# A change to a kernel

A Trainium2 kernel in Tile. Each change is traced through the code before it is run; then its result is given, and at the end why.

## The inputs

From the reference program:

~~~python
D_MODEL = 1024
BATCH = 1
SEQ = 512
DEPTH = 2
CHUNK = 64
N_EVEN = (DEPTH + 1) // 2
N_ODD = DEPTH // 2
EPS = 1e-6
POOL_WIDTH = D_MODEL // 2
POOL_WINDOWS = (2, 4, 8, 16)
POOL_N_GROUPS = len(POOL_WINDOWS)
POOL_GROUP = POOL_WIDTH // POOL_N_GROUPS
ATT_HEAD_DIM = 64
ATT_HEADS = (D_MODEL // 2) // ATT_HEAD_DIM
ATT_WIDTH = ATT_HEADS * ATT_HEAD_DIM
ATT_PREV_CHUNKS = 8
REL_CLIP = 256
MIX_IN = POOL_WIDTH + 3 * ATT_WIDTH
MIX_OUT = POOL_WIDTH + ATT_WIDTH
SSM_EXPAND = 2
SSM_D_INNER = SSM_EXPAND * D_MODEL
SSM_HEAD_DIM = 64
SSM_HEADS = SSM_D_INNER // SSM_HEAD_DIM
SSM_GROUPS = 8
SSM_HEADS_PER_GROUP = SSM_HEADS // SSM_GROUPS
SSM_D_STATE = 128
SSM_D_CONV = 4
SSM_CONV_DIM = SSM_D_INNER + 2 * SSM_GROUPS * SSM_D_STATE
SSM_IN = SSM_D_INNER + SSM_CONV_DIM + SSM_HEADS
DT_MIN = 0.001
DT_MAX = 0.1
MOE_GROUPS = 4
MOE_EXPERTS_PER_GROUP = 8
MOE_EXPERTS = MOE_GROUPS * MOE_EXPERTS_PER_GROUP
MOE_TOP_K = 2
MOE_D_FF = D_MODEL // 8
N_EVEN_2 = (DEPTH + 1) // 2
def setup_inputs(seed=0):
    out = dict(first_inputs(seed))
    for name, value in second_inputs(seed + 1).items():
        if name != "x":
            out[name + "_2"] = value
    return out
def setup_inputs(seed=0):
    import zlib
    import numpy as np
    out = dict(_drawn_inputs(seed))
    spreads = {}
    factors = {'pool_scale': 3.438,
     'rel_bias': 4.537,
     'ssm_conv_b': 5.634,
     'ssm_norm_w': 2.728,
     'moe_b_group': 6.864,
     'moe_b_expert': 6.677,
     'ev_q_norm_2': 8.0,
     'ev_k_norm_2': 8.0,
     'ev_v_norm_2': 3.865,
     'od_a_re_2': 64.0,
     'od_log_dt_2': 18.171,
     'od_b_re_2': 29.136,
     'od_b_im_2': 28.168,
     'od_c_re_2': 29.672,
     'od_c_im_2': 29.168,
     'ffn_conv_b_2': 3.437,
     'od_a_im_2': 6.325}
    for name, (base, spread) in spreads.items():
        noise = np.random.default_rng([zlib.crc32(name.encode()), seed]).standard_normal(out[name].shape)
        drawn = base * np.exp(spread * noise) if base else spread * noise
        out[name] = __import__('jax').numpy.asarray(drawn.astype(out[name].dtype))
    for name, factor in factors.items():
        out[name] = (out[name] * factor).astype(out[name].dtype)
    return out
~~~

## The kernel

This version passes the check below. Parts that the changes do not touch are left out, as marked.

~~~python
import math
from contextlib import ExitStack
import numpy as np
import concourse.bass as bass
import concourse.tile as tile
from concourse import mybir
F32 = mybir.dt.float32
F32R = mybir.dt.float32r
I32 = mybir.dt.int32
AF = mybir.ActivationFunctionType
ALU = mybir.AluOpType
PSUM = bass.MemoryType.PSUM
DRAM = bass.MemoryType.DRAM
ADD, MUL, SUB, MAX, MIN = ALU.add, ALU.mult, ALU.subtract, ALU.max, ALU.min
T = 512
EPS = 1e-6
CAP = 128
MOE_W = 4
ENG = [mybir.EngineType.PE, mybir.EngineType.DVE, mybir.EngineType.Activation, mybir.EngineType.Pool]
def _pack(w):
    k, n = w.shape
    return np.ascontiguousarray(
        w.reshape(k // 128, 128, n // 128, 128).transpose(2, 1, 0, 3)).reshape(n // 128, 128, k)
def _pack_tail(w):
    k, n = w.shape
    return np.ascontiguousarray(w.reshape(k // 128, 128, n).transpose(1, 0, 2)).reshape(128, k // 128 * n)
def _col(v):
    return v.reshape(-1, 128).T
def _padcol(v):
    return np.concatenate([v.reshape(-1, 1), np.zeros((128 - v.size, 1), np.float32)])
_COLS = {}
def layout(i):
# ... lines 33 to 35 left out
    at = 0
    def col(name, m):
        nonlocal at
        _COLS[name] = (at, m.shape[1])
        at += m.shape[1]
        cols.append(m)
# ... lines 42 to 61 left out
    col("qg", np.tile(f["ev_q_norm_2"][0], 2).reshape(128, 1))
    col("kg", np.tile(f["ev_k_norm_2"][0], 2).reshape(128, 1))
# ... lines 64 to 95 left out
    def pair(v):
        return v.reshape((32, 2, 64) + v.shape[2:]).transpose((1, 2, 0) + tuple(range(3, v.ndim + 1)))
# ... lines 98 to 106 left out
def build(tc, A, out, dbg=None, upto=None, cap=CAP):
    with ExitStack() as ctx:
        _build(ctx, tc, A, out, dbg or {}, upto, cap)
def _build(ctx, tc, A, out, dbg, upto, cap):
    nc = tc.nc
    V, S, G, PE = nc.vector, nc.scalar, nc.gpsimd, nc.tensor
    def pool(stack, name, **kw):
        return stack.enter_context(tc.tile_pool(name=name, bufs=1, reuse_waits="tile", **kw))
# ... lines 115 to 119 left out
    def tl(p, shape, tag, bufs=1, dt=F32):
        return p.tile(list(shape), dt, name=tag, tag=tag, bufs=bufs)
    def f_(tag="f", bufs=8, n=T):
        return tl(fp, [128, n], tag, bufs)
    phase = {}
    def ps_(tag="ps", bufs=3):
        return tl(pp if tag in ("ps", "pm") else phase["px"], [128, T], tag, bufs)
    def dump(name, aps):
        if name in dbg:
            for c, ap in enumerate(aps):
                nc.sync.dma_start(dbg[name][c], ap)
    cols = tl(cp, A["cols"].shape, "cols")
    nc.scalar.dma_start(cols, A["cols"])
    def C(name, j=0, n=1):
        o = _COLS[name][0]
        return cols[:, o + j:o + j + n]
# ... lines 136 to 141 left out
    G.iota(jp, pattern=[[1, 128]], base=0, channel_multiplier=-1)
    ident = tl(cp, [128, 128], "ident")
    V.tensor_scalar(ident, jp, 0.0, None, op0=ALU.is_equal)
    before = tl(cp, [128, 128], "before")
    V.tensor_scalar(before, jp, 0.0, None, op0=ALU.is_gt)
# ... lines 147 to 163 left out
    def split(src, hi, lo, scale=None):
        if scale is None:
            S.activation(hi, src, AF.Copy)
            V.tensor_tensor(lo, src, hi.bitcast(F32), op=SUB)
        else:
            S.activation(hi, src, AF.Copy, scale=scale)
            V.scalar_tensor_tensor(lo, src, scale, hi.bitcast(F32), op0=MUL, op1=SUB)
    def hl(p, bufs, src=None, scale=None):
        hi = tl(p, [128, T], "hi", bufs, F32R)
        lo = tl(p, [128, T], "lo", bufs, F32R)
        if src is not None:
            split(src, hi, lo, scale)
        return hi, lo
    def wload(src, n, parts=1):
        w = tl(wp, [128, 1024], "w", 3)
        nc.sync.dma_start(w[:, :n] if parts == 1 else w[:, :n].rearrange("p (a k) -> p a k", a=parts), src)
        wh = tl(wp, [128, 1024], "wh", 2, F32R)
        wl = tl(wp, [128, 1024], "wl", 2, F32R)
        split(w[:, :n], wh[:, :n], wl[:, :n])
        return wh, wl
    first = []
    def ahead(*srcs):
        first.extend(wload(*s) for s in srcs)
    def lin(src, acts, m=128, ps=None):
# ... lines 188 to 191 left out
        while k < nk:
            n = min(8, nk - k)
            wh, wl = first.pop(0) if first else wload(src[:, k * m:(k + n) * m], n * m)
            for j in range(n):
                h, l = acts[k + j]
                a, b = wh[:, j * m:(j + 1) * m], wl[:, j * m:(j + 1) * m]
                last = k + j == nk - 1
                PE.matmul(ps[:m], a, h, start=(k + j == 0), stop=False)
                PE.matmul(ps[:m], a, l, start=False, stop=False)
                PE.matmul(ps[:m], b, h, start=False, stop=last)
            k += n
        return ps
    def newton(v, n, tag):
        i = tl(fp, [128, n], tag + "i", 2, I32)
        V.tensor_scalar(i, v.bitcast(I32), 1, None, op0=ALU.logical_shift_right)
        y = tl(fp, [128, n], tag + "y", 2)
        V.tensor_scalar(y.bitcast(I32), i, -1.0, float(0x5f3759df), op0=MUL, op1=ADD)
        t = tl(fp, [128, n], tag + "t", 2)
        for _ in range(3):
            V.tensor_tensor(t, y, y, op=MUL)
            V.scalar_tensor_tensor(t, t, -0.5, v, op0=MUL, op1=MUL)
            V.scalar_tensor_tensor(y, t, 1.5, y, op0=ADD, op1=MUL)
        return y
    def sumsq(srcs, scale=None):
        acc = f_("acc", 1)
        for c, x in enumerate(srcs):
# ... lines 218 to 222 left out
            if c:
                V.tensor_tensor(acc, acc, q, op=ADD)
        st = ps_("pm", 2)
        for i in range(4):
            PE.matmul(st[:, i:i + 1], acc[:, i * 128:(i + 1) * 128], ones[:, 0:1], start=True, stop=True)
        return st
    def rstd_of(st, n=1024.0, eps=EPS, w=4, tag="rs"):
        v = tl(fp, [128, w], tag + "v", 2)
        V.tensor_scalar(v, st[:, :w], 1.0 / n, eps, op0=MUL, op1=ADD)
        return newton(v, w, tag)
    def bcast(y, tag="rb", bufs=1, p_=None):
        p = ps_("pm", 2)
        for i in range(4):
            PE.transpose(p[:, i * 128:(i + 1) * 128], y[:, i:i + 1].to_broadcast([128, 128]), ident)
        if tag is None:
            return p
        r = tl(p_ or fp, [128, T], tag, bufs)
        S.activation(r, p, AF.Copy)
        return r
    cact = tl(cp, [128, 8], "cact")
    S.activation(cact, C("c", 0, 8), AF.Silu)
    mods = [tl(cp, [128, 48], f"mod{l}") for l in range(2)]
    def modulate(l, seg, st):
        o = slice(seg * 8, seg * 8 + 8)
        V.tensor_tensor(mods[l][:, o], st[:, :8], C(f"ada_b{l}", seg * 8, 8), op=ADD)
        if seg in (1, 4):
            n = C(f"n1_{l}", 0, 8) if seg == 1 else C(f"n2_{l}", 0, 8)
            V.scalar_tensor_tensor(mods[l][:, o], mods[l][:, o], 1.0, n, op0=ADD, op1=MUL)
    def ada(l, seg, eng, p, bufs=2, lag=0):
# ... lines 252 to 263 left out
        for _ in range(lag):
            yield
        st = ps_("pm", 2)
        for j in range(8):
            PE.matmul(st[:, j:j + 1], acc[:, j * 128:(j + 1) * 128], ones[:, 0:1], start=True, stop=True)
        modulate(l, seg, st)
        yield
    def ada_now(l, seg, p):
# ... lines 272 to 279 left out
        rs = f_()
        S.activation(rs, r, AF.Copy)
        st = ps_("pm", 2)
        for j in range(4):
            PE.matmul(st[:, j:j + 5:4], rs[:, j * 128:(j + 1) * 128], sel, start=True, stop=True)
        modulate(l, seg, st)
    def chain(*gens):
        for g in gens:
            yield from g
    def step(g, n=1):
        for _ in range(n):
            next(g, None)
    def drain(g):
        for _ in g:
            pass
    def mod(l, seg, c):
        return mods[l][:, seg * 8 + c:seg * 8 + c + 1]
    def norm_mod(l, p, bufs, rb=None):
        if rb is None:
            rb = bcast(rstd_of(sumsq(xs)))
        acts = []
        for c in range(8):
            t = f_()
            V.scalar_tensor_tensor(t, xs[c], mod(l, 1, c), rb, op0=MUL, op1=MUL)
            h, lo = hl(p, bufs)
            S.activation(h, t, AF.Identity, bias=mod(l, 0, c))
            V.scalar_tensor_tensor(lo, t, mod(l, 0, c), h.bitcast(F32), op0=ADD, op1=SUB)
            acts.append((h, lo))
        return acts
    def residual(l, seg, c, ps):
        V.scalar_tensor_tensor(xs[c], ps, mod(l, seg, c), xs[c], op0=MUL, op1=ADD)
    def v_rows(vT, vt, c):
        p = ps_("pm", 2)
        for j in range(4):
            PE.transpose(p[:, j * 128:(j + 1) * 128], vT[:, j * 128:(j + 1) * 128], ident)
        V.tensor_copy(vt[:, :, c * 128:(c + 1) * 128], p.rearrange("p (j f) -> p j f", j=4))
    def attend(ap, c, qT, kT, vt, biases, o):
        def values(i, pts):
            for j in range(i + 1):
                for h in range(2):
                    f = (2 * c + h) * 64
                    PE.matmul(o[64 * h:64 * h + 64, i * 128:(i + 1) * 128], vt[:, j, f:f + 64],
                              pts[h][:, j * 128:(j + 1) * 128], start=(j == 0), stop=(j == i))
        late = None
        for i in range(4):
            w = 128 * (i + 1)
            pts = []
            for h in range(2):
                pb = 64 * h
                sp = ps_("pa", 2)
                PE.matmul(sp[:, :w], qT[pb:pb + 64, i * 128:w], kT[pb:pb + 64, :w], start=True, stop=True)
                s = tl(ap, [128, T], "S", 2)
                m = tl(ap, [128, 4], "m", 6)
# ... lines 333 to 340 left out
                V.tensor_scalar(s[:, :w], s[:, :w], m[:, 3:4], None, op0=MUL)
                tp = ps_("pm", 2)
                for j in range(i + 1):
                    PE.transpose(tp[:, j * 128:(j + 1) * 128], s[:, j * 128:(j + 1) * 128], ident)
                pt = tl(ap, [128, T], "PT", 4)
                S.activation(pt[:, :w], tp[:, :w], AF.Copy)
                pts.append(pt)
            if late:
# ... lines 349 to 351 left out
    def mixer0(rb):
        with ExitStack() as st:
# ... lines 354 to 366 left out
            def pooled(g):
                ps = ps_()
                PE.matmul(ps, pw[:, g], ys[g], start=True, stop=True)
                mixed[g] = hl(op, 12, ps, C("psc", g))
            for g in range(4):
                w = 2 << g
                u = f_()
                S.activation(u, lin(A["w_mi"][g], acts), AF.Copy)
                cur = u
                for e in range(g + 1):
# ... lines 377 to 391 left out
            for c in range(4):
# ... lines 393 to 396 left out
                q = tl(ap, [128, T], "q", 2)
                S.activation(q, lq, AF.Copy, scale=0.125)
                k = tl(ap, [128, T], "k", 2)
                S.activation(k, lin(A["w_mi"][8 + c], acts), AF.Copy)
                v = f_()
                S.activation(v, lin(A["w_mi"][12 + c], acts), AF.Copy)
                v_rows(v, vt, c)
                o = ps_("po", 1)
# ... lines 405 to 423 left out
    desc = tl(cp, [128, 8], "desc")
    G.iota(desc, pattern=[[-1, 8]], base=8, channel_multiplier=0, allow_small_or_imprecise_dtypes=True)
    io = tl(cp, [128, 128], "io")
    G.iota(io, pattern=[[1, 128]], base=0, channel_multiplier=0, allow_small_or_imprecise_dtypes=True)
    tok = tl(cp, [128, 4], "tok")
    G.iota(tok, pattern=[[128, 4]], base=0, channel_multiplier=1, allow_small_or_imprecise_dtypes=True)
    srows = tl(dp, [512, 1024], "srows")
    srows2 = tl(dp, [1024, 1024], "srows2")
    pp_d = tl(dp, [2, 8, 128, T], "pp_d")
    def ple_proj(l, p):
# ... lines 434 to 440 left out
        for n in range(8):
# ... lines 442 to 444 left out
            t = f_()
            S.activation(t, lin(A[f"w_pp{l}"][n], acts), AF.Copy, scale=0.5)
            nc.sync.dma_start(pp_d[l, n], t)
            yield
    def moe(l, mp):
        with ExitStack() as st:
# ... lines 451 to 471 left out
            lT = tl(ep, [128, T], "lT")
            S.activation(lT, lp, AF.Copy)
            lq = ps_("pm", 2)
            for i in range(4):
                PE.matmul(lq[:, i * 36:(i + 1) * 36], lT[:, i * 128:(i + 1) * 128], fold, start=True, stop=True)
            lg = tl(ep, [128, 4, 36], "lg")
            V.tensor_tensor(lg, lq[:, :144].rearrange("p (i e) -> p i e", i=4),
                            br[:, None, :].to_broadcast([128, 4, 36]), op=ADD)
            def b3(a, n):
                return a[:, :, None].to_broadcast([128, 4, n])
            def first_max(v, n, tag):
                m = tl(ep, [128, 4], tag + "m")
                V.tensor_reduce(m, v, axis=mybir.AxisListType.X, op=MAX)
                o = tl(ep, [128, 4, n], tag + "o")
                V.tensor_tensor(o, v, b3(m, n), op=ALU.is_ge)
                d = desc[:, 8 - n:][:, None, :].to_broadcast([128, 4, n])
                V.tensor_tensor(o, o, d, op=MUL)
                k = tl(ep, [128, 4], tag + "k")
                V.tensor_reduce(k, o, axis=mybir.AxisListType.X, op=MAX)
                V.tensor_tensor(o, o, b3(k, n), op=ALU.is_equal)
                return m, o
# ... lines 493 to 519 left out
            rp = ps_("pa", 2)
            PE.matmul(rp[:, 0:128], before, both.rearrange("p i e -> p (i e)"), start=True, stop=False)
            for i in range(3):
                n = 3 - i
                PE.matmul(rp[:, 32 * (i + 1):128].rearrange("p (n e) -> p n e", n=n), ones,
                          both[:, i:i + 1, :].to_broadcast([128, n, 32]), start=False, stop=(i == 2))
            off = tl(ep, [128, 32], "off")
            V.tensor_tensor_scan(off, ones[:, 0:32], cn[:, 0:32], 0.0, op0=MUL, op1=ADD)
# ... lines 528 to 551 left out
            for i in range(4):
                for q in range(2):
                    p = ps_("pm", 2)
                    for c in range(4):
                        PE.transpose(p[:, c * 128:(c + 1) * 128], h2[4 * q + c][:, i * 128:(i + 1) * 128], ident)
                    S.activation(hr[i][:, q * 512:(q + 1) * 512], p, AF.Copy)
                nc.sync.dma_start(srows[i * 128:(i + 1) * 128], hr[i])
            ti = tl(ep, [128, 8], "ti", 1, I32)
# ... lines 560 to 563 left out
            P = tl(ep, [128, 8, 128], "hh", 2, F32R).bitcast(F32)
            V.tensor_tensor(P, io[:, None, :].to_broadcast([128, 8, 128]), pf[:, :, None].to_broadcast([128, 8, 128]),
                            op=ALU.is_equal)
            Q = tl(ep, [128, 2, 4, 8], "Q")
# ... lines 568 to 579 left out
            for t in range(8):
                g = yr[t]
                G.indirect_dma_start(out=g, out_offset=None, in_=srows,
                                     in_offset=bass.IndirectOffsetOnAxis(ap=at[:, t:t + 1], axis=0),
                                     bounds_check=511, oob_is_err=False)
                for q in range(2):
                    p = ps_("pm", 2)
                    for c in range(4):
                        PE.transpose(p[:, c * 128:(c + 1) * 128], g[:, (4 * q + c) * 128:(4 * q + c + 1) * 128], ident)
                    o = hT[:, 4 * q:4 * q + 4, t * 128:(t + 1) * 128]
                    pv = p.rearrange("p (c t) -> p c t", c=4)
                    if q:
                        S.activation(o, pv, AF.Copy)
                    else:
                        V.tensor_copy(o, pv)
# ... lines 595 to 598 left out
            def weights(src):
                ws = [tl(mp, [128, 1024], "we", MOE_W) for _ in range(2)] + [tl(wp, [128, 1024], "w", 3)]
                for n in range(3):
                    nc.sync.dma_start(ws[n], src[:, n * 1024:(n + 1) * 1024])
                return ws
            def second(w2, hd, v):
                for q in range(2):
                    p = ps_()
                    for c in range(4):
                        PE.matmul(p[:, c * 128:(c + 1) * 128], w2[:, (4 * q + c) * 128:(4 * q + c + 1) * 128], hd,
                                  start=True, stop=True)
                    o = yT[q][:, :, bass.ds(v, 128)]
                    pv = p.rearrange("p (c t) -> p c t", c=4)
                    if q:
                        S.activation(o, pv, AF.Copy)
                    else:
                        V.tensor_copy(o, pv)
            def place(w, e):
                return nc.values_load(ow[0:1, w, e], engines=ENG, min_val=0, max_val=1024)
            def begin(e):
                v = place(0, slice(e, e + 1))
                ws = weights(A["w_ex"][l, e])
                hh = tl(ep, [128, 8, 128], "hh", 2, F32R)
                hl_ = tl(ep, [128, 8, 128], "hl", 2, F32R)
                win = hT[:, :, bass.ds(v, 128)]
                S.activation(hh, win, AF.Copy)
                G.tensor_tensor(hl_, win, hh.bitcast(F32), op=SUB)
                return ws, v, hh, hl_
            turn = [0]
            def halves(w):
                p, n = (ep, 1) if turn[0] % 3 == 2 else (wp, 2)
                turn[0] += 1
                wh = tl(p, [128, 1024], "wh", n, F32R)
                wl = tl(p, [128, 1024], "wl", n, F32R)
                split(w, wh, wl)
                return wh, wl
            def turned(hd):
                p = ps_("pm", 2)
                PE.transpose(p[:, 0:128], hd, ident)
                ht = tl(ep, [128, 128], "ht", 2)
                S.activation(ht, p[:, 0:128], AF.Copy)
                return ht
            late, now = None, begin(0)
# ... lines 642 to 681 left out
            for t in range(8):
                g = hr[t]
                for q in range(2):
                    p = ps_("pm", 2)
                    for c in range(4):
                        PE.transpose(p[:, c * 128:(c + 1) * 128], yT[q][:, c, t * 128:(t + 1) * 128], ident)
                    if q:
                        S.activation(g[:, 512:], p, AF.Copy)
                    else:
                        V.tensor_copy(g[:, :512], p)
                nc.sync.dma_start(srows2[t * 128:(t + 1) * 128], g)
            for i in range(4):
                for a in range(2):
                    G.indirect_dma_start(out=hr[4 * a + i], out_offset=None, in_=srows2,
                                         in_offset=bass.IndirectOffsetOnAxis(ap=pi_[:, a, i:i + 1], axis=0),
                                         bounds_check=1023, oob_is_err=False)
                S.activation(hr[i], hr[i], AF.Copy, scale=wt[:, 0, i:i + 1])
                V.scalar_tensor_tensor(hr[i], hr[4 + i], wt[:, 1, i:i + 1], hr[i], op0=MUL, op1=ADD)
            for c in range(8):
# ... lines 701 to 722 left out
    def mixer1(upto):
        with ExitStack() as st:
# ... lines 725 to 733 left out
            with ExitStack() as s2:
# ... lines 735 to 746 left out
                nc.scalar.dma_start(acs_d, acs)
                tp = ps_("pm", 2)
                for i in range(4):
                    PE.transpose(tp[:, i * 64:i * 64 + 32], dt[:, i * 128:(i + 1) * 128], ident[:32, :32])
# ... lines 751 to 757 left out
            def conv(ci, bufs):
                ps = lin(A["w_si"][16 + ci], acts)
                c = tl(ap, [128, T], "cv", bufs)
                S.activation(c, ps, AF.Identity, scale=hw[:, 3, ci:ci + 1], bias=hw[:, 4, ci:ci + 1])
                for d in (1, 2, 3):
                    V.scalar_tensor_tensor(c[:, d:], ps[:, :T - d], hw[:, 3 - d, ci:ci + 1], c[:, d:], op0=MUL, op1=ADD)
                t = f_()
                S.activation(t, c, AF.Tanh)
                V.scalar_tensor_tensor(c, t, 1.0, c, op0=ADD, op1=MUL)
                return c
# ... lines 768 to 770 left out
            for g in range(8):
# ... lines 772 to 775 left out
                X = [conv(2 * g + j, 4) for j in range(2)]
                bp = ps_("pm", 2)
                for i in range(4):
                    PE.transpose(bp[:, i * 128:(i + 1) * 128], Bt[:, i * 128:(i + 1) * 128], ident)
# ... lines 780 to 782 left out
                for i in range(4):
                    xp = ps_("pm", 2)
                    for j in range(2):
                        PE.transpose(xp[:, j * 128:(j + 1) * 128], X[j][:, i * 128:(i + 1) * 128], ident)
                    V.tensor_tensor(xd[:, i], xp[:, :256].rearrange("p (r d) -> p r d", r=4),
                                    dr[:, i, 0, 4 * g:4 * g + 4][:, :, None].to_broadcast([128, 4, 64]), op=MUL)
                last = bc.rearrange("p r (i t) -> p i r t", i=4)[:, :, :, 127]
                de = tl(ap, [128, 4, 4], "de", 2)
                V.tensor_tensor(de, last, dr[:, :, 1, 4 * g:4 * g + 4], op=SUB)
                S.activation(de, de, AF.Exp)
                dl = tl(ap, [128, 4, 4], "dl", 2)
                S.activation(dl, last, AF.Exp)
                yp = [ps_("py", 2) for _ in range(2)]
                prev = None
                for i in range(4):
                    tk = slice(i * 128, (i + 1) * 128)
                    cbp = ps_("pa", 1)
                    PE.matmul(cbp[:, :128], Bt[:, tk], Ct[:, tk], start=True, stop=True)
                    cb = tl(ap, [128, 128], "cb", 2)
                    V.tensor_tensor(cb, cbp[:, :128], upto_m, op=MUL)
                    M = tl(ap, [128, 4, 128], "M", 1)
                    for r in range(4):
                        V.tensor_scalar(M[:, r], bc[:, r, tk], dr[:, i, 1, 4 * g + r:4 * g + r + 1], 0.0,
                                        op0=SUB, op1=MIN)
                    S.activation(M, M, AF.Exp)
                    V.tensor_tensor(M, M, cb[:, None, :].to_broadcast([128, 4, 128]), op=MUL)
                    if i:
                        cs = tl(ap, [128, 4, 128], "cs", 1)
                        S.activation(cs, bc[:, :, tk], AF.Exp)
                        V.tensor_tensor(cs, cs, Ct[:, None, tk].to_broadcast([128, 4, 128]), op=MUL)
                    o = [yp[r // 2][64 * (r % 2):64 * (r % 2) + 64, tk] for r in range(4)]
                    for rr in ((0, 1), (2, 3)):
                        for r in rr:
                            PE.matmul(o[r], xd[:, i, r], M[:, r], start=True, stop=(i == 0))
                        if i:
                            for r in rr:
                                PE.matmul(o[r], prev[:, r], cs[:, r], start=False, stop=True)
                    if i < 3:
                        xe = tl(ap, [128, 4, 64], "xe", 1)
                        V.tensor_tensor(xe, xd[:, i], de[:, i][:, :, None].to_broadcast([128, 4, 64]), op=MUL)
                        sp = ps_("pa", 1)
                        PE.matmul(sp[:, :256], Br[:, i], xe.rearrange("p r d -> p (r d)"), start=True, stop=True)
                        spv = sp[:, :256].rearrange("p (r d) -> p r d", r=4)
                        nx = tl(ap, [128, 4, 64], "st", 2)
                        if i == 0:
                            V.tensor_copy(nx, spv)
                        else:
                            V.tensor_tensor(nx, prev, dl[:, i][:, :, None].to_broadcast([128, 4, 64]), op=MUL)
                            V.tensor_tensor(nx, nx, spv, op=ADD)
                        prev = nx
                gs = []
                for j in range(2):
                    c = 2 * g + j
                    y = tl(ap, [128, T], "y", 2)
                    V.scalar_tensor_tensor(y, X[j], C("sD", c), yp[j], op0=MUL, op1=ADD)
                    zp = lin(A["w_si"][c], acts)
                    t = f_()
                    S.activation(t, zp, AF.Tanh, scale=0.5)
                    V.scalar_tensor_tensor(t, t, 1.0, zp, op0=ADD, op1=MUL)
                    V.tensor_tensor(y, y, t, op=MUL)
                    gs.append(y)
                rb = bcast(rstd_of(sumsq(gs), 256.0, 4 * EPS), None)
                for j in range(2):
                    V.scalar_tensor_tensor(gs[j], gs[j], C("snw", 2 * g + j), rb, op0=MUL, op1=MUL)
                    outs.append(hl(op, 10, gs[j]))
                step(ag, 5)
                if g % 4 == 3:
                    if g == 7:
                        drain(ag)
                    for n in range(8):
                        residual(1, 2, n, lin(A["w_so"][n][:, 1024 * (g // 4):], outs))
                    outs = []
        dump("xm1", xs)
    k_d = tl(dp, [64, 16, 240], "k_d")
    t_d = tl(dp, [8, 16, 64, 128], "t_d")
    w_d = tl(dp, [128, 32, 2, 128], "w_d")
    v_d = tl(dp, [128, 32, 2, 128], "v_d")
    tab_d = tl(dp, [128, 3, 32, 64], "tab_d")
    u_d = tl(dp, [64, 16, 8, 64], "u_d")
    y_d = tl(dp, [64, 16, 8, 64], "y_d")
    def s5_factors(op, ap):
        od = tl(ap, [128, 3, 32], "od")
        nc.scalar.dma_start(od, A["od_s"])
        lr, li = od[:, 0], od[:, 1]
        def n_(tag, shape=(128, 32), p=ap):
            return tl(p, shape, tag)
        def tt(o, a, b, op):
            V.tensor_tensor(o, a, b, op=op)
        ki = tl(ap, [128, 32], "s_ki", 1, I32)
        kf, q, q2 = n_("s_kf"), n_("s_q"), n_("s_q2")
        def reduce(r, unit, parts):
            V.tensor_scalar(ki, r, 1.0 / unit, None, op0=MUL)
            V.tensor_copy(kf, ki)
            for c in parts:
                V.scalar_tensor_tensor(r, kf, -c, r, op0=MUL, op1=ADD)
        def series(o, z, cs):
            V.tensor_scalar(o, z, cs[-1], cs[-2], op0=MUL, op1=ADD)
            for c in cs[-3::-1]:
                V.tensor_tensor(o, o, z, op=MUL)
                V.tensor_scalar(o, o, c, None, op0=ADD)
        def exp_of(o, z):
            V.tensor_scalar(z, z, -87.0, 88.0, op0=MAX, op1=MIN)
            reduce(z, math.log(2.0), (0.693359375, -2.1219444e-4))
            series(o, z, [1.0 / math.factorial(n) for n in range(11)])
            V.tensor_scalar(ki, kf, 127.0, 8388608.0, op0=ADD, op1=MUL)
            V.tensor_tensor(o, o, ki.bitcast(F32), op=MUL)
        dt = n_("s_dt")
        exp_of(dt, od[:, 2])
        mag, ph = n_("s_mag", p=op), n_("s_ph")
        tt(ph, lr, dt, MUL)
        exp_of(mag, ph)
        tt(ph, li, dt, MUL)
        reduce(ph, math.pi / 2, (1.5703125, 4.8351287841796875e-4, 3.139164786504813e-7))
        sn, cn = n_("s_sn"), n_("s_cn")
        tt(q2, ph, ph, MUL)
        series(sn, q2, [(-1.0) ** n / math.factorial(2 * n + 1) for n in range(8)])
        tt(sn, sn, ph, MUL)
        series(cn, q2, [(-1.0) ** n / math.factorial(2 * n) for n in range(9)])
        V.tensor_scalar(ki, ki, 3, None, op0=ALU.bitwise_and)
        V.tensor_copy(kf, ki)
        ec, es = n_("s_ec"), n_("s_es")
        for e, n in ((ec, 0.0), (es, 1.0)):
            V.tensor_scalar(e, kf, n, None, op0=ALU.is_equal)
            V.tensor_scalar(q, kf, n + 2.0, None, op0=ALU.is_equal)
            tt(e, e, q, SUB)
        pw = n_("s_pw", (128, 32, 9, 2), op)
        uc, us = n_("s_uc", p=op), n_("s_us", p=op)
        tt(uc, cn, ec, MUL)
        tt(q, sn, es, MUL)
        tt(uc, uc, q, SUB)
        tt(us, sn, ec, MUL)
        tt(q, cn, es, MUL)
        tt(us, us, q, ADD)
        ar, ai = n_("s_ar"), n_("s_ai")
        tt(ar, uc, mag, MUL)
        tt(ai, us, mag, MUL)
        den, t = n_("s_den"), n_("s_t")
        tt(den, lr, lr, MUL)
        tt(t, li, li, MUL)
        tt(den, den, t, ADD)
        V.reciprocal(den, den)
        nr, cr, ci = n_("s_nr"), n_("s_cr", p=op), n_("s_ci", p=op)
        V.tensor_scalar(nr, ar, -1.0, None, op0=ADD)
        tt(cr, nr, lr, MUL)
        tt(t, ai, li, MUL)
        tt(cr, cr, t, ADD)
        tt(cr, cr, den, MUL)
        tt(ci, ai, lr, MUL)
        tt(t, nr, li, MUL)
        tt(ci, ci, t, SUB)
        tt(ci, ci, den, MUL)
        V.memset(pw[:, :, 0, 0], 1.0)
        V.memset(pw[:, :, 0, 1], 0.0)
        for m in range(1, 9):
            p0, p1 = pw[:, :, m - 1, 0], pw[:, :, m - 1, 1]
            tt(pw[:, :, m, 0], p0, ar, MUL)
            tt(t, p1, ai, MUL)
            tt(pw[:, :, m, 0], pw[:, :, m, 0], t, SUB)
            tt(pw[:, :, m, 1], p0, ai, MUL)
            tt(t, p1, ar, MUL)
            tt(pw[:, :, m, 1], pw[:, :, m, 1], t, ADD)
        for _ in range(3):
            tt(mag, mag, mag, MUL)
            tt(q, us, us, MUL)
            tt(us, uc, us, MUL)
            tt(us, us, us, ADD)
            tt(uc, uc, uc, MUL)
            tt(uc, uc, q, SUB)
        z = n_("s_z", (128, 112))
        V.memset(z, 0.0)
        for c in range(8):
            nc.scalar.dma_start(k_d.rearrange("g c m -> (g c) m")[c * 128:(c + 1) * 128, 0:112], z)
        return pw, uc, us, mag, cr, ci
    def s5_setup(ap, pw, uc, us, mag, cr, ci):
        def tt(o, a, b, op):
            G.tensor_tensor(o, a, b, op=op)
        for q in range(8):
            gq = slice(4 * q, 4 * q + 4)
            om = tl(ap, [128, 4, 4, 16], "s_om", 2)
            G.dma_start(om, A["od_m"][:, :, gq])
            x = tl(ap, [128, 4, 9, 16], "s_x")
            def cmul(re, im, pr, pi_, mr, mi, x, nmi=None):
                tt(re, pr, mr, MUL)
                tt(x, pi_, mi, MUL)
                tt(re, re, x, SUB)
                tt(im, pr, mi if nmi is None else nmi, MUL)
                tt(x, pi_, mr, MUL)
                tt(im, im, x, ADD if nmi is None else SUB)
            def wide(a, shape):
                return a[:, :, :, None].to_broadcast(shape)
            bb = tl(ap, [128, 2, 4, 16], "s_bb", 2)
            xb = tl(ap, [128, 4, 16], "s_xb")
            csh = [128, 4, 16]
            cmul(bb[:, 0], bb[:, 1], cr[:, gq, None].to_broadcast(csh), ci[:, gq, None].to_broadcast(csh),
                 om[:, 0], om[:, 1], xb)
            gsh, vsh = [128, 4, 8, 16], [128, 4, 9, 16]
            gr, gi_ = tl(ap, gsh, "s_gr", 2), tl(ap, gsh, "s_gi", 2)
            cmul(gr, gi_, wide(pw[:, gq, 0:8, 0], gsh), wide(pw[:, gq, 0:8, 1], gsh),
                 bb[:, 0, :, None, :].to_broadcast(gsh), bb[:, 1, :, None, :].to_broadcast(gsh), x[:, :, 0:8])
            vr, vi = tl(ap, vsh, "s_vr", 2), tl(ap, vsh, "s_vi", 2)
            G.tensor_scalar(xb, om[:, 3], -1.0, 0.0, op0=MUL, op1=ADD)
            cmul(vr, vi, wide(pw[:, gq, :, 0], vsh), wide(pw[:, gq, :, 1], vsh),
                 om[:, 2, :, None, :].to_broadcast(vsh), om[:, 3, :, None, :].to_broadcast(vsh), x,
                 xb[:, :, None, :].to_broadcast(vsh))
            for a, v in ((0, vr), (1, vi)):
                G.dma_start(v_d[:, gq, a].rearrange("p g (m c) -> p g m c", c=16), v[:, :, 1:9])
            tb = tl(ap, [128, 3, 4, 64], "s_tab")
            xt = x.rearrange("p a b c -> p (a b c)").rearrange("p (a c) -> p a c", a=4)
            G.tensor_copy(tb[:, 0, :, 0], uc[:, gq])
            G.tensor_copy(tb[:, 1, :, 0], us[:, gq])
            for b in range(6):
                n = 1 << b
                sh = [128, 4, n]
                cmul(tb[:, 0, :, n:2 * n], tb[:, 1, :, n:2 * n], tb[:, 0, :, n - 1:n].to_broadcast(sh),
                     tb[:, 1, :, n - 1:n].to_broadcast(sh), tb[:, 0, :, 0:n], tb[:, 1, :, 0:n], xt[:, :, 0:n])
            G.tensor_copy(tb[:, 2], mag[:, gq, None].to_broadcast([128, 4, 64]))
            G.memset(tb[:, 2, :, 0:1], 0.0)
            G.dma_start(tab_d[:, :, gq], tb)
            yield
            for h in range(2):
                p = ps_("pm", 2)
                for g in range(2):
                    for a, m in ((0, gr), (1, gi_)):
                        PE.transpose(p[:, (2 * g + a) * 128:(2 * g + a + 1) * 128],
                                     m[:, 2 * h + g].rearrange("p l c -> p (l c)"), ident)
                w = tl(ap, [128, 2, 2, 128], "s_w", 1)
                S.activation(w.rearrange("p g a m -> p (g a m)"), p, AF.Copy)
                g0 = 4 * q + 2 * h
                for l in range(8):
                    nc.scalar.dma_start(w_d[16 * (7 - l):16 * (7 - l) + 16, g0:g0 + 2], w[16 * l:16 * l + 16])
            for ab in range(2):
                pr = slice(64 * ab, 64 * ab + 64)
                p = ps_("pm", 2)
                for e in range(4):
                    o = p[:16, e * 128:(e + 1) * 128]
                    PE.matmul(o, bb[pr, 0, e], vr[pr, e, 0:8].rearrange("p m c -> p (m c)"), start=True, stop=False)
                    PE.matmul(o, bb[pr, 1, e], vi[pr, e, 0:8].rearrange("p m c -> p (m c)"), start=False, stop=True)
                k = tl(ap, [16, 4, 128], "s_k", 1)
                S.activation(k.rearrange("p g m -> p (g m)"), p[:16], AF.Copy)
                g0 = 8 * q + ab
                nc.scalar.dma_start(k_d[g0:g0 + 7:2, :, 112:240].rearrange("g c m -> c g m"), k)
            yield
        for t in range(8):
            nc.scalar.dma_start(t_d[t], k_d[:, :, 112 - 16 * t:240 - 16 * t].rearrange("g c m -> c g m"))
    def mixer3():
        with ExitStack() as st:
            phase["px"] = pool(st, "px3", space=PSUM)
            ap = pool(st, "mix3")
            hp = pool(st, "h3")
            bp = pool(st, "s5")
            rb = bcast(rstd_of(sumsq(xs)))
            us, U, acts = [], [], []
            for c in range(8):
                u = tl(ap, [128, 8, 64], f"u{c}")
                V.scalar_tensor_tensor(u.rearrange("p t j -> p j t"), xs[c].rearrange("p (j t) -> p j t", t=8),
                                       C("nm_1", c), rb.rearrange("p (j t) -> p j t", t=8), op0=MUL, op1=MUL)
                nc.sync.dma_start(u_d[8 * c:8 * c + 8].rearrange("g c t j -> (g c) (t j)"), u.rearrange("p t j -> p (t j)"))
                us.append(u)
                if c % 2:
                    q = c // 2
                    x = tl(bp, [128, 16, 64], f"U{q}")
                    for t in range(8):
                        (nc.scalar if t % 2 else nc.sync).dma_start(x[16 * t:16 * t + 16], u_d[16 * q:16 * q + 16, :, t].rearrange("g c j -> c g j"))
                    U.append(x)
            def states(q):
                w = tl(bp, [128, 8, 2, 128], "w5", 4)
                G.dma_start(w, w_d[:, 8 * q:8 * q + 8])
                tb = tl(bp, [128, 3, 8, 64], "tab", 2)
                G.dma_start(tb, tab_d[:, :, 8 * q:8 * q + 8])
                s = []
                for a in range(2):
                    p = ps_()
                    for e in range(8):
                        for ab in range(2):
                            PE.matmul(p[64 * ab:64 * ab + 64, e * 64:e * 64 + 64], w[:, e, a, 64 * ab:64 * ab + 64],
                                      U[q][:, 2 * e + ab], start=True, stop=True)
                    s.append(p)
                tr, ti, rr = (tb[:, i].rearrange("p g j -> p (g j)") for i in range(3))
                X = tl(bp, [128, 2, 8, 64], "X", 2)
                V.memset(X[:, :, :, 0:1], 0.0)
                b, m = [], []
                for a in range(2):
                    b.append(tl(bp, [128, T], f"b{a}", 2))
                    m.append(tl(bp, [128, T], f"m{a}", 1))
                    V.tensor_tensor(b[a], s[a], tr, op=MUL)
                    V.tensor_tensor(m[a], s[1 - a], ti, op=MUL)
                    V.tensor_tensor(b[a], b[a], m[a], op=SUB if a else ADD)
                    V.tensor_tensor_scan(b[a], rr, b[a], 0.0, op0=MUL, op1=ADD)
                for a in range(2):
                    o = X[:, a, :, 1:]
                    v = [y.rearrange("p (g j) -> p g j", g=8)[:, :, :63] for y in (b[0], b[1], m[a])]
                    V.tensor_tensor(o, v[a], tb[:, 0, :, :63], op=MUL)
                    V.tensor_tensor(v[2], v[1 - a], tb[:, 1, :, :63], op=MUL)
                    V.tensor_tensor(o, o, v[2], op=ADD if a else SUB)
                return X
            def outputs(q, X):
                tm = tl(bp, [128, 16, 128], "w5", 4)
                G.dma_start(tm, t_d[:, :, 16 * q:16 * q + 16].rearrange("t c g m -> (t c) g m"))
                v = tl(bp, [128, 8, 2, 128], "w5", 4)
                G.dma_start(v, v_d[:, 8 * q:8 * q + 8])
                for ab in range(2):
                    pr = slice(64 * ab, 64 * ab + 64)
                    p = ps_("py", 2)
                    for e in range(8):
                        o = p[:, e * 64:e * 64 + 64]
                        PE.matmul(o, tm[:, 2 * e + ab], U[q][:, 2 * e + ab], start=True, stop=False)
                        for a in range(2):
                            PE.matmul(o, v[pr, e, a], X[pr, a, e], start=False, stop=(a == 1))
                    y = tl(bp, [128, T], "y5", 2)
                    S.activation(y, p, AF.Copy)
                    g0 = 16 * q + ab
                    for t in range(8):
                        (nc.scalar if t % 2 else nc.sync).dma_start(
                            y_d[g0:g0 + 15:2, :, t].rearrange("g c j -> c g j"),
                            y[16 * t:16 * t + 16].rearrange("p (g j) -> p g j", g=8))
                for c in (2 * q, 2 * q + 1):
                    y = f_()
                    nc.sync.dma_start(y, y_d[8 * c:8 * c + 8].rearrange("g c t j -> (g c) (t j)"))
                    V.scalar_tensor_tensor(y, us[c].rearrange("p t j -> p (t j)"), C("sd", c), y, op0=MUL, op1=ADD)
                    if "s5" in dbg:
                        nc.sync.dma_start(dbg["s5"][c], y)
                    S.activation(y, y, AF.Gelu_apprx_tanh)
                    acts.append(hl(hp, 8, y))
            X = [states(0)]
            for q in range(4):
                if q < 3:
                    X.append(states(q + 1))
                outputs(q, X[q])
            for n in range(8):
                pa = lin(A["w_gl"][n], acts)
                pb = lin(A["w_gl"][8 + n], acts)
                t = f_()
                S.activation(t, pb, AF.Tanh, scale=0.5)
                V.scalar_tensor_tensor(t, t, 1.0, pa, op0=ADD, op1=MUL)
                xv = xs[n].rearrange("p (j t) -> p j t", t=8)
                V.scalar_tensor_tensor(xv, t.rearrange("p (t j) -> p j t", t=8), 0.5, xv, op0=MUL, op1=ADD)
        dump("b2m1", xs)
    nck_d = tl(dp, [8, T], "nck_d")
    def mixer2(sp):
        with ExitStack() as st:
            phase["px"] = pool(st, "px2", space=PSUM)
            hp = pool(st, "h2")
            ap = pool(st, "mix2")
            ahead((A["w_et"], 64), (A["w_ei"][8], 1024))
            s1 = sumsq(xs)
            r1 = rstd_of(s1, tag="ra")
            acts, fw = [], []
            for c in range(8):
                V.tensor_scalar(xs[c], xs[c], C("fin", c), None, op0=MUL)
                acts.append(hl(hp, 12, xs[c], C("nm_0", c)))
            s2 = sumsq(xs)
            v2 = tl(fp, [128, 4], "v2")
            V.tensor_tensor(v2, r1, r1, op=MUL)
            V.tensor_tensor(v2, v2, s2[:, :4], op=MUL)
            r2 = rstd_of(v2, tag="rc")
            r12 = tl(fp, [128, 4], "r12")
            V.tensor_tensor(r12, r1, r2, op=MUL)
            rb1 = bcast(r1)
            rb = bcast(r12, "rb2", 1, ap)
            for c in range(8):
                V.tensor_tensor(xs[c], xs[c], rb1, op=MUL)
            dump("xf", xs)
            fps = lin(A["w_et"], acts, m=8)
            with ExitStack() as s2:
                lp = pool(s2, "lse2")
                fg = tl(lp, [8, T], "fg")
                V.tensor_tensor(fg, fps[:8], rb[:8], op=MUL)
                V.tensor_scalar(fg, fg, C("bfg")[:8], None, op0=ADD)
                l1 = log1pexp(fg, 8, lp, "ls")
                V.scalar_tensor_tensor(fg, fg, 0.0, l1, op0=MIN, op1=SUB)
                on = tl(lp, [8, T], "on")
                V.memset(on, 1.0)
                cs = tl(lp, [8, T], "cs")
                V.tensor_tensor_scan(cs, on, fg, 0.0, op0=MUL, op1=SUB)
                nc.scalar.dma_start(nck_d, cs)
            vt = tl(ap, [128, 4, T], "vt")
            gk = tl(ap, [128, 1], "gk")
            V.scalar_tensor_tensor(gk, C("kg"), 0.125, C("qg"), op0=MUL, op1=MUL)
            mixed = [None] * 8
            for c in range(4):
                qk = []
                st_ = ps_("pm", 2)
                for a in range(2):
                    t = tl(ap, [128, T], "qk", 3)
                    V.tensor_tensor(t, lin(A["w_ei"][8 + 4 * a + c], acts), rb, op=MUL)
                    q = f_()
                    S.activation(q, t, AF.Square)
                    for i in range(4):
                        PE.matmul(st_[:, 8 * a + 2 * i:8 * a + 2 * i + 2], q[:, i * 128:(i + 1) * 128], blk2,
                                  start=True, stop=True)
                    qk.append(t)
                y = rstd_of(st_, 64.0, EPS, 16, "rq")
                ye = tl(ap, [128, 16, 64], "ye", 1)
                S.activation(ye, y[:, :, None].to_broadcast([128, 16, 64]), AF.Copy)
                for a in range(2):
                    p = ps_("pm", 2)
                    for i in range(4):
                        e = ye[:, 8 * a + 2 * i:8 * a + 2 * i + 2].rearrange("p a b -> p (a b)")
                        PE.transpose(p[:, i * 128:(i + 1) * 128], e, ident)
                    if a:
                        V.scalar_tensor_tensor(qk[a], qk[a], gk, p, op0=MUL, op1=MUL)
                    else:
                        V.tensor_tensor(qk[a], qk[a], p, op=MUL)
                v = f_()
                V.tensor_tensor(v, lin(A["w_ei"][16 + c], acts), rb, op=MUL)
                v_rows(v, vt, c)
                o = ps_("po", 1)
                bs = []
                for h in (2 * c, 2 * c + 1):
                    b = tl(ap, [128, T], "bias", 2)
                    nc.scalar.dma_start(b, nck_d[h:h + 1].to_broadcast([128, T]))
                    bd = tl(ap, [128, 4, 128], "biasd", 2)
                    G.tensor_tensor(bd, b.rearrange("p (i t) -> p i t", i=4),
                                    cmask[:, None, :].to_broadcast([128, 4, 128]), op=ADD)
                    def bias(i, b=b, bd=bd):
                        r = [(0, 128 * i, b[:, :128 * i])] if i else []
                        return r + [(128 * i, 128 * (i + 1), bd[:, i])]
                    bs.append(bias)
                attend(ap, c, qk[0], qk[1], vt, bs, o)
                mixed[4 + c] = hl(hp, 12, o)
            ws = tl(ap, [128, 4, 128], "ws")
            nc.scalar.dma_start(ws, A["w_sp"])
            V.tensor_tensor(ws, ws, upto_m[:, None, :].to_broadcast([128, 4, 128]), op=MUL)
            bs = tl(ap, [128, 4, 128], "bs")
            nc.scalar.dma_start(bs, A["b_sp"].partition_broadcast(128))
            ys = []
            for g in range(4):
                v = f_()
                V.tensor_tensor(v, lin(A["w_ei"][4 + g], acts), rb, op=MUL)
                S.activation(v, v, AF.Gelu_apprx_tanh)
                p = ps_("pm", 2)
                for i in range(4):
                    PE.transpose(p[:, i * 128:(i + 1) * 128], v[:, i * 128:(i + 1) * 128], ident)
# ... lines 1216 to 1220 left out
                r = rstd_of(s_, 128.0, EPS, 4, "rg")
                vr = f_()
                V.tensor_tensor(vr.rearrange("p (i c) -> p i c", i=4), p.rearrange("p (i c) -> p i c", i=4),
                                r[:, :, None].to_broadcast([128, 4, 128]), op=MUL)
                u = f_()
# ... lines 1226 to 1228 left out
                for i in range(4):
                    PE.matmul(sv[:, i * 128:(i + 1) * 128], vr[:, i * 128:(i + 1) * 128], ws[:, g], start=True, stop=True)
                y = tl(ap, [128, T], "gy", 2)
                V.scalar_tensor_tensor(y.rearrange("p (i t) -> p i t", i=4), sv.rearrange("p (i t) -> p i t", i=4),
# ... lines 1233 to 1276 left out
    def ple(l):
        with ExitStack() as st:
            hp = pool(st, f"hp{l}")
            pr = [tl(hp, [128, T], f"pp{n}") for n in range(8)]
            for n in range(8):
                nc.sync.dma_start(pr[n], pp_d[l, n])
            hq = pool(st, f"hq{l}")
            acts = [hl(hq, 8, xs[c]) for c in range(8)]
            rb = bcast(rstd_of(sumsq(xs)))
            for n in range(8):
                t = f_()
                V.tensor_tensor(t, lin(A[f"w_pg{l}"][n], acts), rb, op=MUL)
                S.activation(t, t, AF.Tanh, scale=0.5)
                V.scalar_tensor_tensor(t, t, 1.0, pr[n], op0=ADD, op1=MUL)
                V.tensor_tensor(xs[n], xs[n], t, op=ADD)
        dump(f"b2p{l}", xs)
# ... lines 1293 to 1330 left out
def kernel(**inputs):
    import concourse.bacc as bacc
    from concourse.bass_utils import run_bass_kernel_spmd
    nc = bacc.Bacc("TRN2", target_bir_lowering=False, num_devices=1)
    arrays, aps = {}, {}
    for name, a in layout(inputs).items():
        arrays[f"in_{name}_dram"] = a
        aps[name] = nc.dram_tensor(f"in_{name}_dram", a.shape, mybir.dt.from_np(a.dtype), kind="ExternalInput").ap()
    out = nc.dram_tensor("out_0_dram", (8, 128, T), F32, kind="ExternalOutput").ap()
# ... lines 1340 to 1345 left out
~~~

## The check

Each version is built for the chip and then run in the instruction-level simulator with its race detector on. The run must end, and the outputs must be finite and agree with the reference within bounds. A version can fail by a data race, a semaphore race, a deadlock, NaN or inf, wrong values, a read of memory that it has not written, or a refusal by the build. The simulator fills memory that was never written with NaN and refuses most reads of bytes that still belong to an earlier tile. Tile gives a tile its slot at its first write; tiles of one tag take their slots in the order in which the code first writes them, while other ready work may be reordered; a deadlock over slots is found when the kernel is built. The race detector takes semaphore waits and drains, with what follows from them, as order. Queue order serves between TensorE's matmuls and transposes, except in the row-tile case below; on another engine it does not order a compute instruction's write after an earlier compute instruction's read, whatever the distance. It also counts as data races, when nothing orders them, two engines on one PSUM bank and 32-partition quadrant, reads included; two matmuls from different row tiles of one tiling mode into one bank and quadrant; and two Pool instructions in which different Q7 cores both read or both write the same 16 partitions, the cores being counted from each operand's start partition. A wait on an engine's compute instruction covers its earlier compute instructions. Most reads of SBUF or PSUM bytes last written under another tensor's name are refused, padding included.

## Change 1, to the kernel above

~~~diff
--- before.py
+++ after.py
@@ -970,7 +970,9 @@
                 tt(im, im, x, ADD if nmi is None else SUB)
             def wide(a, shape):
                 return a[:, :, :, None].to_broadcast(shape)
-            bb = tl(ap, [128, 2, 4, 16], "s_bb", 2)
+            bf = tl(ap, [128, 144], "s_bb", 2)
+            G.memset(bf[:, 128:], 0.0)
+            bb = bf[:, 0:128].rearrange("p (a e c) -> p a e c", a=2, e=4)
             xb = tl(ap, [128, 4, 16], "s_xb")
             csh = [128, 4, 16]
             cmul(bb[:, 0], bb[:, 1], cr[:, gq, None].to_broadcast(csh), ci[:, gq, None].to_broadcast(csh),
@@ -1010,17 +1012,19 @@
                 g0 = 4 * q + 2 * h
                 for l in range(8):
                     nc.scalar.dma_start(w_d[16 * (7 - l):16 * (7 - l) + 16, g0:g0 + 2], w[16 * l:16 * l + 16])
+            p = ps_("pm", 2)
             for ab in range(2):
                 pr = slice(64 * ab, 64 * ab + 64)
-                p = ps_("pm", 2)
-                for e in range(4):
-                    o = p[:16, e * 128:(e + 1) * 128]
-                    PE.matmul(o, bb[pr, 0, e], vr[pr, e, 0:8].rearrange("p m c -> p (m c)"), start=True, stop=False)
-                    PE.matmul(o, bb[pr, 1, e], vi[pr, e, 0:8].rearrange("p m c -> p (m c)"), start=False, stop=True)
-                k = tl(ap, [16, 4, 128], "s_k", 1)
-                S.activation(k.rearrange("p g m -> p (g m)"), p[:16], AF.Copy)
-                g0 = 8 * q + ab
-                nc.scalar.dma_start(k_d[g0:g0 + 7:2, :, 112:240].rearrange("g c m -> c g m"), k)
+                for a, m in ((0, vr), (1, vi)):
+                    for e in range(4):
+                        PE.matmul(p[32 * e:32 * e + 32, ab * 128:(ab + 1) * 128],
+                                  bf[pr, (4 * a + e) * 16:(4 * a + e) * 16 + 32],
+                                  m[pr, e, 0:8].rearrange("p m c -> p (m c)"), start=(a == 0), stop=(a == 1))
+            k = tl(ap, [128, 2, 128], "s_k", 1)
+            S.activation(k.rearrange("p g m -> p (g m)"), p[:, 0:256], AF.Copy)
+            for e in range(4):
+                g0 = 8 * q + 2 * e
+                nc.scalar.dma_start(k_d[g0:g0 + 2, :, 112:240].rearrange("g c m -> c g m"), k[32 * e:32 * e + 16])
             yield
         for t in range(8):
             nc.scalar.dma_start(t_d[t], k_d[:, :, 112 - 16 * t:240 - 16 * t].rearrange("g c m -> c g m"))
~~~

### Trace

1. The diff, hunk by hunk.
- Hunk 1: `bb` becomes a view of the first 128 columns of a new tile `bf` of shape [128, 144], tag "s_bb", 2 slots. A Pool memset zeroes columns 128..143.
- Hunk 2a: `p = ps_("pm", 2)` moves out of the `ab` loop, so both `ab` halves write one PSUM tile.
- Hunk 2b: the matmuls take a 32-column stationary slice of `bf`. The output goes to partitions `32*e..32*e+31`, columns `ab*128..(ab+1)*128`. The loop order becomes `a` outer, `e` inner.
- Hunk 2c: `k` grows to [128, 2, 128]. One activation reads `p[:, 0:256]`, and four DMAs go to `k_d[g0:g0+2]` from `k[32*e:32*e+16]`.

2. Who writes `bf` before the matmuls read it? The first `cmul` writes `bb[:, 0]` (columns 0..63) and `bb[:, 1]` (columns 64..127) on all 128 partitions. The slice start is `(4*a+e)*16` and its width is 32. For a=0, e=0 it covers 0..31. For a=0, e=3 it covers 48..79. For a=1, e=3 it covers 112..143. The last slice ends exactly at 144, and its tail is the memset range. All bytes read are written under the name `bf` on every trip of `q`, because the memset sits inside the loop.

3. The memset and its neighbours on Pool. Before it stands `G.dma_start(om, ...)`, and after it the `cmul` products into columns 0..127. The memset starts at partition 0 and covers 128 partitions, so core k writes partitions 16k..16k+15, as it does in the `cmul` instructions. No two cores share a 16-partition group, and the columns are disjoint from those of `cmul`. The memset is the tile's first write, so it takes the slot. With 2 slots, trip q=2 waits for the release of trip q=0's `bf`, whose last readers are trip 0's matmuls, earlier in the program. No cycle forms. The growth is 64 bytes per slot.

4. Is the arithmetic preserved? The old code computed, for group pair (e, ab), `bb[pr,0,e].T @ vr[pr,e] + bb[pr,1,e].T @ vi[pr,e]`, 16 rows by 128 columns. In the new code, output rows `32e..32e+15` come from stationary columns `(4a+e)*16..+15`, which equal `bb[pr, a, e]`. Rows `32e+16..32e+31` hold products with the next block or with zeros. They are finite and never leave `k`, since the DMA takes `k[32*e:32*e+16]`.

5. The destination index. The old `k_d[g0:g0+7:2]` with `g0 = 8q+ab` put element e at group `8q + ab + 2e`. The new `g0 = 8q + 2e` with `k[..., ab, :]` puts it at `8q + 2e + ab`. For q=0, e=0 that is groups 0 and 1. For q=3, e=2 it is 28 and 29. For q=7, e=3 it is 62 and 63, inside the 64 rows of `k_d`. The destination `c g m` is [16, 2, 128] and matches the source. The mapping agrees with the old one.

6. The written-bits with `a` outer. For ab=0, a=0, each e has `start=True` and writes 32 partitions from 32e, so it clears only quadrant e of the bank. The Trainium skill, "PSUM — Partial Sum Buffer", states that a first matmul clears the bits, not the data, of the bank on the quadrants it writes, and that groups in different quadrants are independent. The a=1 matmuls therefore find their bits set and accumulate. For ab=1, the `start=True` matmuls clear the bits over columns 0..127 too, but in program order those groups are already finished and their data stays. In issue order the sums are right.

7. Are the operands legal? The stationary operand and the moving operand both start at partition `64*ab`, with K=64. The output starts at 0, 32, 64 or 96 with M=32 and N=128, 512 bytes inside one bank. The Trainium skill, "TensorE: Matmul & The Clock Gate", gives tile positions at 0/32/64/96, with the row taken from the operands' start partition and the column from the output's start partition, and it reports a measured 16-tile packing that uses all four column positions. The same page carries a note on a hardware bug in quadrant 3 of one bus table; the Trainium skill does not say that the build refuses an output at partition 96. A refusal is possible but not shown by the printed lines.

8. Which bank do the two row tiles write? `ps_("pm", 2)` is [128, 512] fp32, 2048 bytes per partition, one bank. For ab=0 the operands lie on partitions 0..63, the row tile at 0. For ab=1 they lie on 64..127, the row tile at 64. All sixteen matmuls have K=64 and M=32, one tiling mode. The matmul (ab=0, a=1, e=0) writes quadrant 0, bytes 0..511 of the bank. The matmul (ab=1, a=0, e=0), four instructions later, writes quadrant 0, bytes 512..1023 of the same bank. The same pairing holds for quadrants 1, 2 and 3.

9. Does anything order these pairs? In the old code the line `p = ps_("pm", 2)` inside the `ab` loop gave each row tile its own tile, and two live PSUM tiles do not share a bank. Reuse of a slot went through the activation that read it. That line now stands outside the loop, and the activation between the halves is gone. Between the last ab=0 matmul and the first ab=1 matmul no instruction of another engine touches `p`. The ab=1 matmuls read `bf`, `vr` and `vi`, written by Pool before either half, so any wait there is on Pool and says nothing about completion of the ab=0 matmuls. Tile gives two TensorE instructions queue order only. The check accepts queue order between TensorE instructions except across row tiles of one tiling mode in one bank and quadrant. The Trainium skill, "PSUM — Partial Sum Buffer", states that different row tiles cannot access one bank at the same time, that software has to synchronise them, and that the collision was measured as an error. Disjoint columns do not help, because the rule goes by bank and quadrant. The conflict stands on trip q=0.

10. The remaining places. `S.activation(k..., p[:, 0:256])` reads all 128 partitions and 256 columns, every one written by a matmul, and Tile makes it wait for TensorE. `k` has one slot of 1024 bytes per partition, down from 2048. Its next write waits for four DMA reads instead of one. The DMA source starts at partition 32e through dim 0. One "pm" allocation fewer per trip lowers slot pressure. The caller of `s5_setup` lies in lines left out.

11. Weighing. Values, indices and initialisation close in steps 2 to 6. A build refusal for the output at partition 96 would come earlier but is only possible. The unordered writes from row tiles 0 and 64 into one bank and quadrant are certain on every schedule, since no wait lies between them. The forecast is a data race, reported in the first trip of `s5_setup`.

Verdict before the run: it fails with a data race (chance of passing: 5 in 100).

### Result

The version failed with a data race.

~~~text
PsumBankConflict: PSUM bank conflict (core 0): PE WRITE(pm_15566) and the earlier PE WRITE(pm_15566) both use PSUM bank 0, partitions 0-31, and nothing orders them: the earlier instruction is PE instruction #6779 and engine PE is only synchronized with PE instructions through #6768. PSUM collision: two Tensor Engine matmuls from different row tiles (stationary operands at SBUF partitions 0 and 64, tiling mode 64x32) write the same PSUM bank quadrant (partitions 0-31 and 0-31) without ordering. The PE array runs different row tiles of one tiling mode concurrently; on trn2 this is NRT error 1004 (PSUM_COLLISION) at 4 or more fp32 columns per matmul and silently wrong sums at 1-2 columns.
Prior Instruction I-15571 :  PE Matmult wait:S[Pool_49]>=200 out=[dt.float32@pm_15566_set:[[512, 32], [1, 128]]] in=[dt.float32@s_vi_15324_set:[[576, 64], [1, 128]], dt.float32@s_bb_15306_set+64:[[144, 64], [1, 32]]] start_tensor_calc=False stop_tensor_calc=True tile_size=(64, 32) tile_position=(0, 0) 
Current Instruction I-15575 :  PE Matmult out=[dt.float32@pm_15566_set+128:[[512, 32], [1, 128]]] in=[dt.float32@s_vr_15323_set+36864:[[576, 64], [1, 128]], dt.float32@s_bb_15306_set+9216:[[144, 64], [1, 32]]] start_tensor_calc=True stop_tensor_calc=False tile_size=(64, 32) tile_position=(64, 0) 
~~~

## Trying a fix

Step 9 found this fault: I-15571 (row tile 0, `s_vi`) and I-15575 (row tile 64, `s_vr`) both write `pm_15566`, bank 0, partitions 0-31, and PE is synchronized only through #6768. Each `ab` half needs its own PSUM tile again, evacuated into its half of `k`.

~~~diff
--- before.py
+++ after.py
@@ -1013,7 +1013,8 @@
                 for l in range(8):
                     nc.scalar.dma_start(w_d[16 * (7 - l):16 * (7 - l) + 16, g0:g0 + 2], w[16 * l:16 * l + 16])
-            p = ps_("pm", 2)
+            k = tl(ap, [128, 2, 128], "s_k", 1)
             for ab in range(2):
                 pr = slice(64 * ab, 64 * ab + 64)
+                p = ps_("pm", 2)
                 for a, m in ((0, vr), (1, vi)):
                     for e in range(4):
@@ -1021,6 +1022,5 @@
                                   bf[pr, (4 * a + e) * 16:(4 * a + e) * 16 + 32],
                                   m[pr, e, 0:8].rearrange("p m c -> p (m c)"), start=(a == 0), stop=(a == 1))
-            k = tl(ap, [128, 2, 128], "s_k", 1)
-            S.activation(k.rearrange("p g m -> p (g m)"), p[:, 0:256], AF.Copy)
+                S.activation(k[:, ab], p[:, ab * 128:(ab + 1) * 128], AF.Copy)
             for e in range(4):
                 g0 = 8 * q + 2 * e
~~~

The two live `pm` tiles occupy different banks, and a reused slot waits for the activation that read it, which waited for its matmuls. Within one half the row tile is constant, so queue order serves. Each activation reads only the 128 columns its half wrote, on all partitions, and both fill `k` before the DMAs. Slots stay at two and `k` keeps its size. A second fault in the overlapping 32-column slices or the four DMAs remains possible but unlikely. Chance of passing: 91 in 100.

The patched version passed the check.

The run confirms that the patched version passes the check; it was not run on a chip. The patch cures the fault: each row tile writes a tile and bank of its own. It gives up part of the change, the PSUM tile shared by both halves and the single 256-column activation; `bf`, the 32-column slices, the wider `k` and the four DMAs stay. No other printed place needs mending.

## Why change 1 failed

The deciding rule stands in the check and in the Trainium skill, "PSUM — Partial Sum Buffer": different row tiles of one tiling mode must not access one bank and quadrant at the same time, and software has to synchronize them. Before the change, the allocation inside the `ab` loop protected these lines. That page reports error 1004 at 4 or more fp32 columns per matmul, and these write 128, so a run on the chip would likely report it whenever the two overlap (not run).

The trace in hindsight. Steps 8 and 9 decided it, and they hold. Step 8 named the reported pair, (ab=0, a=1, e=0) and (ab=1, a=0, e=0), four instructions apart, in quadrant 0.

The doubt of step 7, a refusal for an output at partition 96, is settled: this version was built and run, and the patched version keeps `p[32 * e:32 * e + 32, ...]`. Its pass also supports steps 2 to 5 in the simulator, and step 6 except for what it says of `ab` = 1: there the second half has its own tile, so its `start=True` matmuls no longer clear bits in the first half's bank. The message shows quadrant 0 only; quadrants 1 to 3 follow from the code. The placing on trip q=0 is not confirmed by the message. Step 9's claim of queue order alone rested on Tile's stated behaviour, and the message bears it out.

To carry over. When a PSUM allocation is hoisted out of a loop whose trips take matmul operands from different start partitions (here 0 and 64), check whether those row tiles now write the same bank and 32-partition quadrant with no wait between them. Disjoint columns do not separate them; a PSUM tile per row tile does.
